# A change to a kernel

A Trainium2 kernel in Tile. Each change is traced through the code before it is run; then its result is given, and at the end why.

## The inputs

From the reference program:

~~~python
D_MODEL = 1024
BATCH = 1
SEQ = 1024
DEPTH = 2
DEC_BATCH = 8
DEC_SEQ = 1
PAST_LEN = 8192
PAGE_SIZE = 128
N_EVEN = (DEPTH + 1) // 2
N_ODD = DEPTH // 2
EPS = 1e-6
A_WIDTH = D_MODEL
A_HEAD_DIM = 64
A_HEADS = A_WIDTH // A_HEAD_DIM
A_GROUPS = 2
A_STATE = 128
A_CONV = 4
A_CONV_DIM = A_WIDTH + 2 * A_GROUPS * A_STATE
SSD_CHUNK = 128
B_WIDTH = D_MODEL
B_CHUNK = 128
B_GROUPS = B_WIDTH // 128
C_WIDTH = D_MODEL
C_CONV = 31
D_WIDTH = D_MODEL
D_HEADS = 16
D_BLOCK = D_WIDTH // D_HEADS
D_CONV = 4
LRU_C = 8.0
EVEN_IN = 2 * A_WIDTH + 2 * A_GROUPS * A_STATE + A_HEADS + 3 * B_WIDTH
EVEN_MIX = A_WIDTH + B_WIDTH
EVEN_SPLITS = [A_WIDTH, A_WIDTH + A_CONV_DIM, A_WIDTH + A_CONV_DIM + A_HEADS,
               A_WIDTH + A_CONV_DIM + A_HEADS + B_WIDTH,
               A_WIDTH + A_CONV_DIM + A_HEADS + 2 * B_WIDTH]
ODD_IN = 3 * C_WIDTH + 2 * D_WIDTH
ODD_MIX = C_WIDTH + D_WIDTH
ODD_SPLITS = [C_WIDTH, 2 * C_WIDTH, 3 * C_WIDTH, 3 * C_WIDTH + D_WIDTH]
~~~

The reference program's inputs, by name, type and shape:

~~~text
x_prompt: float32 [1, 1024, 1024]
x_sample: float32 [8, 1, 1024]
state_ssm: float32 [1, 8, 16, 64, 128]
state_ssd_conv: float32 [1, 8, 3, 1536]
state_ccv: float32 [1, 8, 30, 1024]
state_lru_conv: float32 [1, 8, 3, 1024]
state_lru: float32 [1, 8, 1024]
norm_even: float32 [1, 1024]
w_in_even: float32 [1, 1024, 5648]
ssd_conv_w: float32 [1, 4, 1536]
ssd_conv_b: float32 [1, 1536]
ssd_dt_bias: float32 [1, 16]
ssd_a_log: float32 [1, 16]
ssd_d: float32 [1, 16]
ssd_norm: float32 [1, 1024]
gmlp_ln_g: float32 [1, 1024]
gmlp_ln_b: float32 [1, 1024]
gmlp_w_s: float32 [1, 8, 128, 128]
gmlp_b_s: float32 [1, 8, 128]
w_out_even: float32 [1, 2048, 1024]
norm_odd: float32 [1, 1024]
w_in_odd: float32 [1, 1024, 5120]
ccv_w: float32 [1, 31, 1024]
ccv_b: float32 [1, 1024]
ccv_ln_g: float32 [1, 1024]
ccv_ln_b: float32 [1, 1024]
lru_conv_w: float32 [1, 4, 1024]
lru_conv_b: float32 [1, 1024]
lru_wa: float32 [1, 16, 64, 64]
lru_ba: float32 [1, 1024]
lru_wx: float32 [1, 16, 64, 64]
lru_bx: float32 [1, 1024]
lru_lambda: float32 [1, 1024]
w_out_odd: float32 [1, 2048, 1024]
final_norm: float32 [1024]
~~~

## The kernel

This version passes the check below.

~~~python
from contextlib import ExitStack
import concourse.bass as bass
import concourse.tile as tile
from concourse import mybir
from concourse._compat import with_exitstack
from concourse.masks import make_identity
F32 = mybir.dt.float32
F32R = mybir.dt.float32r
AF = mybir.ActivationFunctionType
OP = mybir.AluOpType
P = 128
L = 1024
NS = 8
NT = L + NS
CH = NT // 3
NB = 8
NC = 8
EPS = 1e-6
NHEAP = 22
PROW = {}
_r = 0
for _n, _k in (("ssd_norm", 1), ("gmlp_ln_g", 1), ("gmlp_ln_b", 1), ("norm_odd", 1), ("ccv_w", 31), ("ccv_b", 1),
               ("ccv_ln_g", 1), ("ccv_ln_b", 1), ("lru_conv_w", 4), ("lru_conv_b", 1), ("lru_ba", 1), ("lru_bx", 1),
               ("lru_lambda", 1), ("ssd_d", 1), ("ssd_a_log", 1), ("ssd_conv_w", 4), ("ssd_conv_b", 1)):
    PROW[_n] = _r
    _r += _k
PR_ALL = _r
PROW["bc_w"] = _r
PROW["bc_b"] = _r + 4
PR_BC = _r + 5
S_SSD, S_LRUC, S_LRU, S_BC = 0, 24, 48, 56
SR_ALL, SR_BC = 56, 80
@with_exitstack
def tile_trunk(ctx, tc, a, o):
    nc = tc.nc
    V, S, T, G, SY = nc.vector, nc.scalar, nc.tensor, nc.gpsimd, nc.sync
    cp = ctx.enter_context(tc.tile_pool(name="cp", bufs=1))
    wp = ctx.enter_context(tc.tile_pool(name="wp", bufs=2))
    hp = ctx.enter_context(tc.tile_pool(name="hp", bufs=1))
    sp = ctx.enter_context(tc.tile_pool(name="sp", bufs=2))
    pm = ctx.enter_context(tc.tile_pool(name="pm", bufs=2, space=bass.MemoryType.PSUM))
    pside = ctx.enter_context(tc.tile_pool(name="pside", bufs=2, space=bass.MemoryType.PSUM))
    dp = ctx.enter_context(tc.tile_pool(name="dp", bufs=1, space=bass.MemoryType.DRAM))
    def heap(name, shape=None, dt=F32):
        return hp.tile(shape or [P, NT], dt, name=name, tag="heap", bufs=NHEAP)
    def ld(name, shape=None):
        return hp.tile(shape or [P, NT], F32, name=name, tag="ld", bufs=2)
    def mmp(name):
        return pm.tile([P, 3, 512], F32, name=name, tag="mm", bufs=2)
    def side(name):
        return pside.tile([P, 512], F32, name=name, tag="side", bufs=2)
    def dram(name, shape):
        return dp.tile(shape, F32, name=name, tag=name, bufs=1)
    def rowb(src, off, n, parts=P):
        return bass.AP(tensor=src.tensor, offset=src.offset + off, ap=[[0, parts], [1, n]])
    def v3(t):
        return t.rearrange("p (c n) -> p c n", c=3)
    ident = cp.tile([P, P], F32, name="ident")
    make_identity(nc, ident)
    tri = cp.tile([P, P], F32, name="tri")
    ones = cp.tile([P, P], F32, name="ones")
    V.memset(ones, 1.0)
    G.affine_select(out=tri, in_=ones, pattern=[[1, P]], compare_op=OP.is_ge, fill=0.0, base=0, channel_multiplier=-1)
    epsc = cp.tile([P, 1], F32, name="epsc")
    V.memset(epsc, EPS)
    hnh = cp.tile([P, NB, NT], F32R, name="hnh")
    hnl = cp.tile([P, NB, NT], F32R, name="hnl")
    xh_in = [hnh[:, k, :] for k in range(NB)]
    xl_in = [hnl[:, k, :] for k in range(NB)]
    def load_w(src, name):
        K, n = src.shape[0] // P, src.shape[1]
        raw = wp.tile([P, K, n], F32, name="wr_" + name, tag="wr")
        SY.dma_start(raw, src.rearrange("(k p) c -> p k c", p=P))
        wh = wp.tile([P, K, n], F32R, name="wh_" + name, tag="wh")
        S.copy(wh, raw)
        wl = wp.tile([P, K, n], F32R, name="wl_" + name, tag="wl")
        V.tensor_sub(wl, raw, wh.bitcast(F32))
        return wh, wl
    def unit(wh, wl, n0, xh, xl, name):
        ps = mmp("mm_" + name)
        K = len(xh)
        for c in range(3):
            for k in range(K):
                cs = slice(c * CH, (c + 1) * CH)
                w1, w2 = wh[:, k, n0:n0 + P], wl[:, k, n0:n0 + P]
                T.matmul(ps[:, c, :CH], w1, xh[k][:, cs], start=k == 0, stop=False)
                T.matmul(ps[:, c, :CH], w1, xl[k][:, cs], start=False, stop=False)
                T.matmul(ps[:, c, :CH], w2, xh[k][:, cs], start=False, stop=k == K - 1)
        return ps[:, :, :CH]
    def in_unit(w, col, name):
        wh, wl = load_w(w[:, col:col + P], name)
        return unit(wh, wl, 0, xh_in, xl_in, name)
    def split(src, name):
        h = heap("h_" + name, dt=F32R)
        S.copy(h, src)
        l = heap("l_" + name, dt=F32R)
        V.tensor_sub(l, src, h.bitcast(F32))
        return h, l
    def out_quarter(w, row0, mixes, res, name):
        outs = []
        for d in range(4):
            wh, wl = load_w(w[row0:row0 + 512, d * 256:(d + 1) * 256], f"{name}{d}")
            for e in range(2):
                j = 2 * d + e
                ps = unit(wh, wl, e * P, [m[0] for m in mixes], [m[1] for m in mixes], f"{name}{d}{e}")
                r = ld(f"r_{name}{j}")
                SY.dma_start(r, res[j])
                t = heap(f"ro_{name}{j}")
                V.tensor_add(v3(t), ps, v3(r))
                outs.append(t)
                yield j, t
    def run_quarter(w, row0, mixes, res, dst, name):
        for j, t in out_quarter(w, row0, mixes, res, name):
            SY.dma_start(dst[j], t)
    def rstd_bcast(s, n, name):
        ps = side("nst_" + name)
        for c in range(9):
            lo = c * P if c < 8 else NT - P
            T.matmul(ps[:, c:c + 1], s[:, lo:lo + P], ones[:, 0:1], start=True, stop=True)
        st = sp.tile([P, 9], F32, name="st_" + name, tag="nst")
        S.activation(st, ps[:, :9], AF.Sqrt, bias=epsc, scale=1.0 / n)
        V.reciprocal(st, st)
        R = heap("R_" + name)
        ps = mmp("nb_" + name)
        flat = ps.rearrange("p a b -> p (a b)")
        for c in range(9):
            lo, i0 = (c * P, 0) if c < 8 else (L, P - NS)
            T.matmul(flat[:, lo:lo + P - i0], st[:, c:c + 1].to_broadcast([P, P]), ident[:, i0:], start=True, stop=True)
        S.copy(R, flat[:, :NT])
        return R
    x_p, x_s = a["x_prompt"][0], a["x_sample"].rearrange("b t d -> (b t) d")
    w_in_e, w_out_e = a["w_in_even"][0], a["w_out_even"][0]
    w_in_o, w_out_o = a["w_in_odd"][0], a["w_out_odd"][0]
    gb = heap("gb", [P, L])
    S.dma_start(gb, rowb(a["norm_even"], 0, L))
    xts = []
    for c in range(9):
        n = P if c < 8 else NS
        xt = heap(f"xt{c}", [P, L])
        SY.dma_start(xt[:n], x_p[c * P:(c + 1) * P] if c < 8 else x_s)
        xts.append(xt)
    for c in range(9):
        n = P if c < 8 else NS
        xt = xts[c]
        xn = heap(f"xn{c}", [P, L])
        st = sp.tile([P, 1], F32, name=f"xst{c}", tag="xst")
        S.activation(xn[:n], xt[:n], AF.Square, accum_out=st[:n])
        S.activation(st[:n], st[:n], AF.Sqrt, bias=epsc[:n], scale=1.0 / L)
        V.reciprocal(st[:n], st[:n])
        V.scalar_tensor_tensor(xn[:n], xt[:n], st[:n], gb[:n], op0=OP.mult, op1=OP.mult)
        for q in range(2):
            ps = side(f"xnT{c}{q}")
            for i in range(4):
                j = q * 4 + i
                T.transpose(ps[:, i * P:i * P + n], xn[:n, j * P:(j + 1) * P], ident[:n, :n])
            src = ps.rearrange("p (i t) -> p i t", i=4)[:, :, :n]
            dh = hnh[:, q * 4:q * 4 + 4, c * P:c * P + n]
            S.copy(dh, src)
            V.tensor_sub(hnl[:, q * 4:q * 4 + 4, c * P:c * P + n], src, dh.bitcast(F32))
    ps_v = [None] * NB
    ZC, XC, DTC, UC, VC, GC = 0, 1024, 2560, 2576, 3600, 4624
    vg = []
    def v_unit(j):
        ps = in_unit(w_in_e, VC + j * P, f"v{j}")
        t = heap(f"vg{j}")
        S.activation(v3(t), ps, AF.Gelu_apprx_tanh)
        return t
    vg.append(v_unit(0))
    res0 = dram("res0", [NB, P, NT])
    for c in range(9):
        n = P if c < 8 else NS
        xo = heap(f"xo{c}", [P, NB, P])
        for q in range(2):
            ps = side(f"xT{c}{q}")
            for i in range(4):
                j = q * 4 + i
                T.transpose(ps[:, i * P:i * P + n], xts[c][:n, j * P:(j + 1) * P], ident[:n, :n])
            S.copy(xo[:, q * 4:q * 4 + 4, :n], ps.rearrange("p (i t) -> p i t", i=4)[:, :, :n])
        SY.dma_start(res0[:, :, c * P:c * P + n].rearrange("j p t -> p j t"), xo[:, :, :n])
    for j in range(1, 4):
        vg.append(v_unit(j))
    pr = heap("pr", [P, L])
    for name, r in PROW.items():
        if name in ("bc_w", "bc_b", "ssd_d", "ssd_a_log"):
            continue
        src = a[name]
        if name == "ssd_conv_w":
            S.dma_start(pr[r:r + 4], src[0, :, :L])
            S.dma_start(pr[PROW["bc_w"]:PROW["bc_w"] + 4, :512], src[0, :, L:])
        elif name == "ssd_conv_b":
            S.dma_start(pr[r:r + 1], src[:, :L])
            S.dma_start(pr[PROW["bc_b"]:PROW["bc_b"] + 1, :512], src[:, L:])
        elif len(src.shape) == 3:
            S.dma_start(pr[r:r + src.shape[1]], src[0])
        else:
            S.dma_start(pr[r:r + 1], src)
    hrow = sp.tile([2, 16], F32, name="hrow")
    S.dma_start(hrow[0:1], a["ssd_d"])
    S.dma_start(hrow[1:2], a["ssd_a_log"])
    hexp = heap("hexp", [2, 16, 64])
    V.tensor_copy(hexp, hrow[:, :, None].to_broadcast([2, 16, 64]))
    S.dma_start(pr[PROW["ssd_d"]:PROW["ssd_d"] + 2], hexp.rearrange("p h e -> p (h e)"))
    pc = cp.tile([P, NB, PR_BC], F32, name="pc")
    for q in range(2):
        R = PR_BC if q == 0 else PR_ALL
        ps = side(f"pct{q}")
        for i in range(4):
            j = q * 4 + i
            T.transpose(ps[:, i * P:i * P + R], pr[:R, j * P:(j + 1) * P], ident[:R, :R])
        V.tensor_copy(pc[:, q * 4:q * 4 + 4, :R], ps.rearrange("p (i t) -> p i t", i=4)[:, :, :R])
    def pcol(name, j, k=0):
        return pc[:, j, PROW[name] + k:PROW[name] + k + 1]
    sr = heap("sr", [P, L])
    ssc = a["state_ssd_conv"][0].rearrange("b k c -> (b k) c")
    S.dma_start(sr[S_SSD:S_SSD + 24], ssc[:, :L])
    S.dma_start(sr[S_LRUC:S_LRUC + 24], a["state_lru_conv"][0].rearrange("b k c -> (b k) c"))
    S.dma_start(sr[S_LRU:S_LRU + 8], a["state_lru"][0])
    S.dma_start(sr[S_BC:S_BC + 24, :512], ssc[:, L:])
    sc = cp.tile([P, NB, SR_BC], F32, name="sc")
    for q in range(2):
        R = SR_BC if q == 0 else SR_ALL
        ps = side(f"sct{q}")
        for i in range(4):
            j = q * 4 + i
            T.transpose(ps[:, i * P:i * P + R], sr[:R, j * P:(j + 1) * P], ident[:R, :R])
        V.tensor_copy(sc[:, q * 4:q * 4 + 4, :R], ps.rearrange("p (i t) -> p i t", i=4)[:, :, :R])
    for j in range(4, 8):
        vg.append(v_unit(j))
    wsr = ld("wsr", [P, NB, P])
    S.dma_start(wsr, a["gmlp_w_s"][0].rearrange("g t s -> t g s"))
    wsT = heap("wsT", [P, NB, P])
    for q in range(2):
        ps = side(f"wsT{q}")
        for i in range(4):
            T.transpose(ps[:, i * P:(i + 1) * P], wsr[:, q * 4 + i, :], ident)
        V.tensor_mul(wsT[:, q * 4:q * 4 + 4, :], ps.rearrange("p (i t) -> p i t", i=4),
                     tri[:, None, :].to_broadcast([P, 4, P]))
    bsb = ld("bsb", [P, NB, P])
    S.dma_start(bsb, rowb(a["gmlp_b_s"], 0, L).rearrange("p (g t) -> p g t", g=NB))
    biasT = heap("biasT", [P, NB, P])
    for q in range(2):
        ps = side(f"rs{q}")
        T.matmul(ps, ones, wsT[:, q * 4:q * 4 + 4, :].rearrange("p g t -> p (g t)"), start=True, stop=True)
        for i in range(4):
            g = q * 4 + i
            V.scalar_tensor_tensor(biasT[:, g, :], ps[:, i * P:(i + 1) * P], pcol("gmlp_ln_b", g), bsb[:, g, :],
                                   op0=OP.mult, op1=OP.add)
    w00 = cp.tile([P, NB], F32, name="w00")
    S.dma_start(w00, bass.AP(tensor=a["gmlp_w_s"].tensor, offset=a["gmlp_w_s"].offset, ap=[[0, P], [P * P, NB]]))
    gw = cp.tile([P, NB], F32, name="gw")
    V.tensor_mul(gw, w00, pc[:, :, PROW["gmlp_ln_g"]])
    vt = [heap(f"vt{c}", [P, L]) for c in range(8)]
    vs = heap("vs", [NS, L])
    for q in range(2):
        for c in range(9):
            n, lo = (P, c * P) if c < 8 else (NS, L)
            ps = side(f"vT{q}{c}")
            for i in range(4):
                T.transpose(ps[:n, i * P:(i + 1) * P], vg[q * 4 + i][:, lo:lo + n], ident)
            dst = (vt[c] if c < 8 else vs)[:, q * 512:(q + 1) * 512]
            if c % 2:
                S.copy(dst, ps[:n])
            else:
                V.tensor_copy(dst, ps[:n])
    for c in range(9):
        n = P if c < 8 else NS
        t = vt[c] if c < 8 else vs
        bst = sp.tile([P, 2, 6], F32, name=f"bst{c}", tag="bst")
        for q in range(2):
            V.bn_stats(bst[:n, q, :], t[:, q * 512:(q + 1) * 512])
        mv = sp.tile([P, 2], F32, name=f"mv{c}", tag="mv")
        V.bn_aggr(mv[:n], bst[:n])
        S.activation(mv[:n, 1:2], mv[:n, 1:2], AF.Sqrt, bias=epsc[:n])
        V.reciprocal(mv[:n, 1:2], mv[:n, 1:2])
        V.tensor_scalar(t, t, mv[:n, 0:1], mv[:n, 1:2], op0=OP.subtract, op1=OP.mult)
    lgb = ld("lgb", [NS, L])
    S.dma_start(lgb, rowb(a["gmlp_ln_g"], 0, L, NS))
    lbb = ld("lbb", [NS, L])
    S.dma_start(lbb, rowb(a["gmlp_ln_b"], 0, L, NS))
    V.tensor_mul(lgb, lgb, vs)
    V.tensor_add(lgb, lgb, lbb)
    SY.dma_start(o["gmlp_v_sample"].rearrange("a b t d -> (a b t) d"), lgb)
    def ug_block(g):
        pu = in_unit(w_in_e, UC + g * P, f"u{g}")
        u = heap(f"u{g}")
        S.activation(v3(u), pu, AF.Gelu_apprx_tanh)
        pg = in_unit(w_in_e, GC + g * P, f"g{g}")
        s = heap(f"sg{g}")
        S.activation(v3(s), pg, AF.Silu)
        V.tensor_mul(u, u, s)
        for q in range(2):
            ps = side(f"mx{g}{q}")
            for i in range(4):
                T.matmul(ps[:, i * P:(i + 1) * P], vt[q * 4 + i][:, g * P:(g + 1) * P], wsT[:, g, :], start=True, stop=True)
            V.scalar_tensor_tensor(s[:, q * 512:(q + 1) * 512].rearrange("p (i t) -> p i t", i=4),
                                   ps.rearrange("p (i t) -> p i t", i=4), pcol("gmlp_ln_g", g),
                                   biasT[:, g:g + 1, :].to_broadcast([P, 4, P]), op0=OP.mult, op1=OP.add)
        ps = side(f"mxs{g}")
        T.transpose(ps[:, :NS], vs[:, g * P:(g + 1) * P], ident[:NS, :NS])
        V.scalar_tensor_tensor(s[:, L:], ps[:, :NS], gw[:, g:g + 1], biasT[:, g, 0:1].to_broadcast([P, NS]),
                               op0=OP.mult, op1=OP.add)
        V.tensor_mul(u, u, s)
        return split(u, f"mb{g}")
    res1, res2, res3, res4 = (dram(f"res{i}", [NB, P, NT]) for i in (1, 2, 3, 4))
    mb = [ug_block(g) for g in range(4)]
    run_quarter(w_out_e, 1024, mb, res0, res1, "ob0")
    mb = [ug_block(g) for g in range(4, 8)]
    run_quarter(w_out_e, 1536, mb, res1, res2, "ob1")
    draw = heap("draw", [32, NT])
    raw = wp.tile([P, NB, 16], F32, name="wr_dt", tag="wr")
    SY.dma_start(raw, w_in_e[:, DTC:DTC + 16].rearrange("(k p) c -> p k c", p=P))
    whl = wp.tile([P, NB, 32], F32R, name="wh_dt", tag="wh")
    S.copy(whl[:, :, :16], raw)
    V.tensor_sub(whl[:, :, 16:], raw, whl[:, :, :16].bitcast(F32))
    ps = mmp("mm_dt")
    for c in range(3):
        for k in range(NB):
            cs = slice(c * CH, (c + 1) * CH)
            T.matmul(ps[:32, c, :CH], whl[:, k, :], xh_in[k][:, cs], start=k == 0, stop=False)
            T.matmul(ps[:16, c, :CH], whl[:, k, :16], xl_in[k][:, cs], start=False, stop=k == NB - 1)
    S.copy(v3(draw), ps[:32, :, :CH])
    sel = cp.tile([32, 16], F32, name="sel")
    V.tensor_add(sel, ident[:32, :16], ident[:32, 16:32])
    dtb = cp.tile([P, 16], F32, name="dtb")
    S.dma_start(dtb, rowb(a["ssd_dt_bias"], 0, 16))
    ea = cp.tile([P, 16], F32, name="ea")
    S.dma_start(ea, rowb(a["ssd_a_log"], 0, 16))
    S.activation(ea, ea, AF.Exp)
    def softplus(dst, t, n, name):
        tm = sp.tile([P, 4, n], F32, name="spt_" + name, tag="spt", bufs=1)
        e, s, s2, p = (tm[:, i, :] for i in range(4))
        V.scalar_tensor_tensor(e, t, -1.0, t, op0=OP.mult, op1=OP.max)
        S.activation(e, e, AF.Exp, scale=-1.0)
        V.tensor_scalar(s, e, 2.0, None, op0=OP.add)
        V.reciprocal(s, s)
        V.tensor_mul(s, s, e)
        V.tensor_mul(s2, s, s)
        V.tensor_scalar(p, s2, 1.0 / 15.0, None, op0=OP.mult)
        for q in (13.0, 11.0, 9.0, 7.0, 5.0, 3.0):
            V.scalar_tensor_tensor(p, p, 1.0 / q, s2, op0=OP.add, op1=OP.mult)
        V.scalar_tensor_tensor(p, p, 1.0, s, op0=OP.add, op1=OP.mult)
        V.tensor_scalar(e, t, 0.0, None, op0=OP.max)
        V.scalar_tensor_tensor(dst, p, 2.0, e, op0=OP.mult, op1=OP.add)
    dt = cp.tile([P, 144], F32, name="dt")
    ps = side("dtT")
    T.matmul(ps[:, 128:144], draw[:, :P], sel, start=True, stop=True)
    for c in range(9):
        n, lo = (P, c * P) if c < 8 else (NS, L)
        T.matmul(ps[:n, c * 16:(c + 1) * 16], draw[:, lo:lo + n], sel, start=True, stop=True)
    dtr = sp.tile([P, 144], F32, name="dtr", bufs=1)
    V.tensor_add(dtr.rearrange("p (c h) -> p c h", h=16), ps[:, :144].rearrange("p (c h) -> p c h", h=16),
                 dtb[:, None, :].to_broadcast([P, 9, 16]))
    softplus(dt, dtr, 144, "dt")
    dA = cp.tile([P, 128], F32, name="dA")
    V.scalar_tensor_tensor(dA.rearrange("p (c h) -> p c h", h=16), dt[:, :128].rearrange("p (c h) -> p c h", h=16), -1.0,
                           ea[:, None, :].to_broadcast([P, 8, 16]), op0=OP.mult, op1=OP.mult)
    csv = cp.tile([P, 128], F32, name="csv")
    dec = cp.tile([P, 128], F32, name="dec")
    dtot = cp.tile([P, 128], F32, name="dtot")
    ps = side("cs")
    T.matmul(ps[:, :128], tri, dA, start=True, stop=True)
    T.matmul(ps[:, 128:256], ones, dA, start=True, stop=True)
    V.tensor_copy(csv, ps[:, :128])
    V.tensor_sub(dec, ps[:, 128:256], csv)
    S.activation(dec, dec, AF.Exp)
    S.activation(dtot, ps[:, 128:256], AF.Exp)
    csT = heap("csT", [16, 8, P])
    for q in range(2):
        ps = side(f"csT{q}")
        for i in range(4):
            c = q * 4 + i
            T.matmul(ps[:16, i * P:(i + 1) * P], dA[:, c * 16:(c + 1) * 16], tri, start=True, stop=True)
        S.copy(csT[:, q * 4:q * 4 + 4, :], ps[:16].rearrange("p (i t) -> p i t", i=4))
    csd = dram("csd", [8, 16, P])
    SY.dma_start(csd.rearrange("c h l -> h c l"), csT)
    def conv4(rw, dst, w, bcol, srow, j, name):
        pw, pb = PROW[w], PROW[bcol]
        col = lambda k: pc[:, j, pw + k:pw + k + 1]
        S.activation(dst, rw, AF.Identity, bias=pc[:, j, pb:pb + 1], scale=col(3))
        for k in range(3):
            d = 3 - k
            V.scalar_tensor_tensor(dst[:, d:L], rw[:, :L - d], col(k), dst[:, d:L], op0=OP.mult, op1=OP.add)
        st = sc[:, j, srow:srow + 24].rearrange("p (b k) -> p k b", k=3)
        for k in range(3):
            V.scalar_tensor_tensor(dst[:, L:], st[:, k, :], col(k), dst[:, L:], op0=OP.mult, op1=OP.add)
    def tail_rows(t, lo, n, name, *outs):
        ps = side("tl_" + name)
        T.transpose(ps[:n, :P], t[:, lo:lo + n], ident)
        rows = sp.tile([38, P], F32, name="rows_" + name, tag="rows", bufs=3)
        S.copy(rows[:n], ps[:n, :P])
        i = 0
        for dst in outs:
            m = dst.shape[0]
            SY.dma_start(dst, rows[i:i + m])
            i += m
    def x_unit(col, j, bc, dst, name):
        ps = in_unit(w_in_e, XC + col, name)
        rw = heap(f"rw_{name}")
        S.copy(v3(rw), ps)
        conv4(rw, dst, "bc_w" if bc else "ssd_conv_w", "bc_b" if bc else "ssd_conv_b", S_BC if bc else S_SSD, j, name)
        S.activation(dst, dst, AF.Silu)
        tail_rows(rw, L - 3, 11, name, o["ssd_conv_prompt"][0, 0, :, col:col + P], o["ssd_conv_sample"][0, :, 2, col:col + P])
    SY.dma_start(o["ssd_conv_sample"][0, :, 0:2, :], a["state_ssd_conv"][0, :, 1:3, :])
    Bm, Cm, xy = [None, None], [None, None], [None] * 8
    bcs = dram("bcs", [4, NS, P])
    def bc_unit(g):
        Bm[g] = heap(f"B{g}")
        x_unit(1024 + g * P, g, True, Bm[g], f"B{g}")
        Cm[g] = heap(f"C{g}")
        x_unit(1280 + g * P, 2 + g, True, Cm[g], f"C{g}")
        ps = side(f"bcs{g}")
        T.transpose(ps[:NS, :P], Bm[g][:, L:], ident)
        T.transpose(ps[:NS, P:2 * P], Cm[g][:, L:], ident)
        t = sp.tile([NS, 2, P], F32, name=f"bcr{g}", tag="bcr", bufs=1)
        V.tensor_copy(t, ps[:NS, :2 * P].rearrange("p (i t) -> p i t", i=2))
        SY.dma_start(bcs[2 * g:2 * g + 2].rearrange("i b n -> b i n"), t)
    def ssd_group(g):
        h0 = g * 8
        st = heap(f"S{g}", [P, 2, 512])
        for c in range(NC):
            cs = slice(c * P, (c + 1) * P)
            tg = f"{g}_{c}"
            hs = c * 16 + h0
            cb_b = ld("csb" + tg, [P, 8, P])
            SY.dma_start(cb_b, rowb(csd, (c * 16 + h0) * P, 8 * P).rearrange("p (h l) -> p h l", h=8))
            px = side("px" + tg)
            for i in range(4):
                T.transpose(px[:, i * P:(i + 1) * P], xy[g * 4 + i][:, cs], ident)
            xx = heap("xx" + tg, [P, 2, 8, 64])
            V.tensor_mul(xx[:, 0], px.rearrange("p (h e) -> p h e", h=8), dt[:, hs:hs + 8, None].to_broadcast([P, 8, 64]))
            V.tensor_mul(xx[:, 1], xx[:, 0], dec[:, hs:hs + 8, None].to_broadcast([P, 8, 64]))
            pb = side("pb" + tg)
            T.transpose(pb[:, :P], Bm[g][:, cs], ident)
            T.matmul(pb[:, P:2 * P], Bm[g][:, cs], Cm[g][:, cs], start=True, stop=True)
            bt = sp.tile([P, P], F32, name="bt" + tg, tag="bt")
            S.copy(bt, pb[:, :P])
            cbm = sp.tile([P, P], F32, name="cbm" + tg, tag="cbm")
            V.tensor_mul(cbm, pb[:, P:2 * P], tri)
            if c:
                ce = heap("ce" + tg, [P, 8, P])
                S.activation(ce, cb_b, AF.Exp)
                V.tensor_mul(ce, ce, Cm[g][:, None, cs].to_broadcast([P, 8, P]))
            for h in range(8):
                V.tensor_scalar(cb_b[:, h, :], cb_b[:, h, :], csv[:, hs + h:hs + h + 1], 0.0, op0=OP.subtract, op1=OP.min)
            S.activation(cb_b, cb_b, AF.Exp)
            V.tensor_mul(cb_b, cb_b, cbm[:, None, :].to_broadcast([P, 8, P]))
            py = side("py" + tg)
            for h in range(8):
                r0 = (h % 2) * 64
                dst = py[r0:r0 + 64, (h // 2) * P:(h // 2 + 1) * P]
                T.matmul(dst, xx[:, 0, h, :], cb_b[:, h, :], start=True, stop=c == 0)
                if c:
                    T.matmul(dst, st[:, c % 2, h * 64:(h + 1) * 64], ce[:, h, :], start=False, stop=True)
            for i in range(4):
                j = g * 4 + i
                V.scalar_tensor_tensor(xy[j][:, cs], xy[j][:, cs], pcol("ssd_d", j), py[:, i * P:(i + 1) * P],
                                       op0=OP.mult, op1=OP.add)
            pn = side("pn" + tg)
            T.matmul(pn, bt, xx[:, 1].rearrange("p h e -> p (h e)"), start=True, stop=True)
            nw = st[:, (c + 1) % 2, :]
            if c == 0:
                S.copy(nw, pn)
            else:
                V.tensor_mul(nw.rearrange("p (h e) -> p h e", h=8), st[:, c % 2, :].rearrange("p (h e) -> p h e", h=8),
                             dtot[:, hs:hs + 8, None].to_broadcast([P, 8, 64]))
                V.tensor_add(nw, nw, pn)
        pf = side(f"pf{g}")
        for i in range(4):
            T.transpose(pf[:, i * P:(i + 1) * P], st[:, 0, i * P:(i + 1) * P], ident)
        so = heap(f"so{g}", [P, 4, P])
        S.copy(so, pf.rearrange("p (i n) -> p i n", i=4))
        SY.dma_start(o["ssm_prompt"][0, 0, h0:h0 + 8].rearrange("(i h) p n -> (h p) i n", h=2), so)
    dtc = cp.tile([P, NB, NS], F32, name="dtc")
    dAc = cp.tile([P, NB, NS], F32, name="dAc")
    def sample_dt():
        ps = side("dtc")
        dx = heap("dx", [NS, 16, 64])
        V.tensor_copy(dx, dt[:NS, 128:144, None].to_broadcast([NS, 16, 64]))
        dx = dx.rearrange("p h e -> p (h e)")
        for j in range(NB):
            T.matmul(ps[:, j * NS:(j + 1) * NS], dx[:, j * P:(j + 1) * P], ident[:NS, :NS], start=True, stop=True)
        V.tensor_copy(dtc, ps[:, :64].rearrange("p (j b) -> p j b", j=NB))
        eac = sp.tile([P, NB], F32, name="eac")
        S.activation(eac, pc[:, :, PROW["ssd_a_log"]], AF.Exp)
        V.scalar_tensor_tensor(dAc, dtc, -1.0, eac[:, :, None].to_broadcast([P, NB, NS]), op0=OP.mult, op1=OP.mult)
        S.activation(dAc, dAc, AF.Exp)
    def ssd_sample(g):
        bb = heap(f"bb{g}", [P, NS, P])
        SY.dma_start(bb, rowb(bcs, 2 * g * NS * P, NS * P).rearrange("p (b n) -> p b n", b=NS))
        cb = heap(f"cbb{g}", [P, NS, P])
        SY.dma_start(cb, rowb(bcs, (2 * g + 1) * NS * P, NS * P).rearrange("p (b n) -> p b n", b=NS))
        for i in range(4):
            j = g * 4 + i
            h = ld(f"h0_{j}", [P, NS, P])
            SY.dma_start(h, a["state_ssm"][0, :, 2 * j:2 * j + 2].rearrange("b h p n -> (h p) b n"))
            xd = sp.tile([P, 2, NS], F32, name=f"xds{j}", tag="xds")
            V.tensor_mul(xd[:, 0], xy[j][:, L:], dtc[:, j, :])
            V.tensor_mul(h, h, dAc[:, j, :, None].to_broadcast([P, NS, P]))
            t = heap(f"hb{j}", [P, NS, P])
            V.tensor_mul(t, bb, xd[:, 0, :, None].to_broadcast([P, NS, P]))
            V.tensor_add(h, h, t)
            SY.dma_start(o["ssm_sample"][0, :, 2 * j:2 * j + 2].rearrange("b h p n -> (h p) b n"), h)
            V.tensor_mul(t, h, cb)
            V.tensor_reduce(xd[:, 1], t, axis=mybir.AxisListType.X, op=OP.add)
            V.scalar_tensor_tensor(xy[j][:, L:], xy[j][:, L:], pcol("ssd_d", j), xd[:, 1], op0=OP.mult, op1=OP.add)
    sample_dt()
    for g in range(2):
        bc_unit(g)
        for i in range(4):
            j = g * 4 + i
            xy[j] = heap(f"x{j}")
            x_unit(j * P, j, False, xy[j], f"x{j}")
        ssd_sample(g)
        ssd_group(g)
    def z_block(j):
        ps = in_unit(w_in_e, ZC + j * P, f"z{j}")
        t = heap(f"sz{j}")
        S.activation(v3(t), ps, AF.Silu)
        V.tensor_mul(xy[j], xy[j], t)
        S.activation(t, xy[j], AF.Square)
        return t
    ma = [None, None]
    for g in range(2):
        acc = None
        for i in range(4):
            t = z_block(g * 4 + i)
            if acc is None:
                acc = t
            else:
                V.tensor_add(acc, acc, t)
        R = rstd_bcast(acc, 512, f"ga{g}")
        ms = []
        for i in range(4):
            j = g * 4 + i
            V.scalar_tensor_tensor(xy[j], xy[j], pcol("ssd_norm", j), R, op0=OP.mult, op1=OP.mult)
            ms.append(split(xy[j], f"ma{j}"))
        ma[g] = ms
    run_quarter(w_out_e, 0, ma[0], res2, res3, "oa0")
    acc, xT2 = None, []
    for j, t in out_quarter(w_out_e, 512, ma[1], res3, "oa1"):
        SY.dma_start(res4[j], t)
        xT2.append(t)
        sq = heap(f"sq{j}")
        S.activation(sq, t, AF.Square)
        if acc is None:
            acc = sq
        else:
            V.tensor_add(acc, acc, sq)
    R = rstd_bcast(acc, 1024, "odd")
    for j in range(NB):
        V.scalar_tensor_tensor(xT2[j], xT2[j], pcol("norm_odd", j), R, op0=OP.mult, op1=OP.mult)
        S.copy(hnh[:, j, :], xT2[j])
        V.tensor_sub(hnl[:, j, :], xT2[j], hnh[:, j, :].bitcast(F32))
    GAC, GBC, GCC, XDC, GDC = 0, 1024, 2048, 3072, 4096
    ctok = dram("ctok", [NT, L])
    SY.dma_start(o["ccv_sample"][0, :, 0:29, :], a["state_ccv"][0, :, 1:30, :])
    def c_block(j):
        pb = in_unit(w_in_o, GBC + j * P, f"gb{j}")
        sb = heap(f"sb{j}")
        S.activation(v3(sb), pb, AF.Sigmoid)
        pa = in_unit(w_in_o, GAC + j * P, f"ga{j}")
        V.tensor_mul(v3(sb), pa, v3(sb))
        js = slice(j * P, (j + 1) * P)
        tail_rows(sb, L - 30, 38, f"cc{j}", o["ccv_prompt"][0, 0, :, js], o["ccv_sample"][0, :, 29, js])
        return sb
    def conv31(j, gl):
        w = lambda k: pcol("ccv_w", j, k)
        c = heap(f"c{j}")
        S.activation(c, gl, AF.Identity, bias=pcol("ccv_b", j), scale=w(30))
        for k in range(29, -1, -1):
            d = 30 - k
            V.scalar_tensor_tensor(c[:, d:L], gl[:, :L - d], w(k), c[:, d:L], op0=OP.mult, op1=OP.add)
        rows = sp.tile([120, 2, P], F32, name=f"ccs{j}", tag="ccs", bufs=1)
        SY.dma_start(rows, a["state_ccv"][0, :, :, j * P:(j + 1) * P].rearrange("(i b) k c -> (b k) i c", i=2))
        ps = side(f"ccsT{j}")
        for i in range(2):
            T.transpose(ps[:, i * 120:(i + 1) * 120], rows[:, i, :], ident[:120, :120])
        pr_ = sp.tile([P, NS, 30], F32, name=f"ccp{j}", tag="ccp", bufs=1)
        V.tensor_mul(pr_, ps[:, :240].rearrange("p (b k) -> p b k", k=30),
                     pc[:, j:j + 1, PROW["ccv_w"]:PROW["ccv_w"] + 30].to_broadcast([P, NS, 30]))
        rd = sp.tile([P, NS], F32, name=f"ccr{j}", tag="ccr")
        V.tensor_reduce(rd, pr_, axis=mybir.AxisListType.X, op=OP.add)
        V.tensor_add(c[:, L:], c[:, L:], rd)
        stg = heap(f"cs{j}", [P, NB, P])
        for q in range(2):
            ps = side(f"cT{j}{q}")
            for i in range(4):
                T.transpose(ps[:, i * P:(i + 1) * P], c[:, (q * 4 + i) * P:(q * 4 + i + 1) * P], ident)
            S.copy(stg[:, q * 4:q * 4 + 4, :], ps.rearrange("p (i t) -> p i t", i=4))
        SY.dma_start(ctok[:L, j * P:(j + 1) * P].rearrange("(i p) c -> p i c", p=P), stg)
        ps = side(f"cTs{j}")
        T.transpose(ps[:NS, :P], c[:, L:], ident)
        stg = sp.tile([NS, P], F32, name=f"css{j}", tag="css")
        S.copy(stg, ps[:NS, :P])
        SY.dma_start(ctok[L:, j * P:(j + 1) * P], stg)
    cvec = cp.tile([P, NB, 2], F32, name="cvec")
    nl = sp.tile([P, NB], F32, name="nl")
    V.tensor_scalar(nl, pc[:, :, PROW["lru_lambda"]], -1.0, None, op0=OP.mult)
    spl = sp.tile([P, NB], F32, name="spl")
    softplus(spl, nl, NB, "lam")
    V.tensor_scalar(cvec[:, :, 0], spl, -8.0, None, op0=OP.mult)
    V.tensor_scalar(cvec[:, :, 1], spl, 8.0, None, op0=OP.mult)
    SY.dma_start(o["lru_conv_sample"][0, :, 0:2, :], a["state_lru_conv"][0, :, 1:3, :])
    def d_block(j):
        ps = in_unit(w_in_o, XDC + j * P, f"xd{j}")
        rw = heap(f"rwd{j}")
        S.copy(v3(rw), ps)
        js = slice(j * P, (j + 1) * P)
        tail_rows(rw, L - 3, 11, f"lc{j}", o["lru_conv_prompt"][0, 0, :, js], o["lru_conv_sample"][0, :, 2, js])
        xc = heap(f"xc{j}")
        conv4(rw, xc, "lru_conv_w", "lru_conv_b", S_LRUC, j, f"d{j}")
        bd = sp.tile([P, 2, P], F32, name=f"bd{j}", tag="bd")
        V.memset(bd, 0.0)
        for m, wn in enumerate(("lru_wa", "lru_wx")):
            for e in range(2):
                SY.dma_start(bd[e * 64:(e + 1) * 64, m, e * 64:(e + 1) * 64], a[wn][0, 2 * j + e])
        gates = []
        for m, bn in enumerate(("lru_ba", "lru_bx")):
            pg = mmp(f"gt{j}{m}")
            for c in range(3):
                T.matmul(pg[:, c, :CH], bd[:, m, :], xc[:, c * CH:(c + 1) * CH], start=True, stop=True)
            t = rw if m == 0 else heap(f"gi{j}")
            S.activation(v3(t), pg[:, :, :CH], AF.Sigmoid, bias=pcol(bn, j))
            gates.append(t)
        r, gi = gates
        V.tensor_mul(gi, gi, xc)
        av = xc
        S.activation(av, r, AF.Exp, scale=cvec[:, j, 0:1])
        S.activation(r, r, AF.Tanh, scale=cvec[:, j, 1:2])
        sq = heap(f"asq{j}")
        S.activation(sq, av, AF.Square)
        V.scalar_tensor_tensor(r, sq, 1.0, r, op0=OP.add, op1=OP.mult)
        S.activation(r, r, AF.Sqrt)
        V.tensor_mul(gi, gi, r)
        hv = sq
        V.tensor_tensor_scan(hv[:, :L], av[:, :L], gi[:, :L], 0.0, op0=OP.mult, op1=OP.add)
        V.tensor_mul(hv[:, L:], av[:, L:], sc[:, j, S_LRU:S_LRU + NS])
        V.tensor_add(hv[:, L:], hv[:, L:], gi[:, L:])
        tail_rows(hv, L - 1, 9, f"lh{j}", o["lru_prompt"][0, :, js], o["lru_sample"][0, :, js])
        pg = in_unit(w_in_o, GDC + j * P, f"gd{j}")
        S.activation(v3(r), pg, AF.Silu)
        V.tensor_mul(hv, hv, r)
        return split(hv, f"md{j}")
    res5, res6 = dram("res5", [NB, P, NT]), dram("res6", [NB, P, NT])
    for j in range(8):
        conv31(j, c_block(j))
    md = [d_block(j) for j in range(4)]
    run_quarter(w_out_o, 1024, md, res4, res5, "od0")
    md = [d_block(j) for j in range(4, 8)]
    run_quarter(w_out_o, 1536, md, res5, res6, "od1")
    sgc = []
    for j in range(8):
        ps = in_unit(w_in_o, GCC + j * P, f"gc{j}")
        t = heap(f"sgc{j}")
        S.activation(v3(t), ps, AF.Silu)
        sgc.append(t)
    cnT = [None] * 8
    for q in range(3):
        cts = range(q * 4, q * 4 + 4) if q < 2 else [8]
        cn = []
        for c in cts:
            n = P if c < 8 else NS
            t = heap(f"cn{c}", [P, L])
            SY.dma_start(t[:n], ctok[c * P:c * P + n])
            bst = sp.tile([P, 2, 6], F32, name=f"cbst{c}", tag="bst")
            for e in range(2):
                V.bn_stats(bst[:n, e, :], t[:n, e * 512:(e + 1) * 512])
            mv = sp.tile([P, 2], F32, name=f"cmv{c}", tag="mv")
            V.bn_aggr(mv[:n], bst[:n])
            S.activation(mv[:n, 1:2], mv[:n, 1:2], AF.Sqrt, bias=epsc[:n])
            V.reciprocal(mv[:n, 1:2], mv[:n, 1:2])
            V.tensor_scalar(t[:n], t[:n], mv[:n, 0:1], mv[:n, 1:2], op0=OP.subtract, op1=OP.mult)
            cn.append(t)
        for j in range(8):
            n = 512 if q < 2 else NS
            ps = side(f"cnT{j}{q}")
            for i, t in enumerate(cn):
                m = P if q < 2 else NS
                T.transpose(ps[:, i * P:i * P + m], t[:m, j * P:(j + 1) * P], ident[:m, :m])
            yc = heap(f"yc{j}{q}", [P, 512])
            S.activation(yc[:, :n], ps[:, :n], AF.Silu, bias=pcol("ccv_ln_b", j), scale=pcol("ccv_ln_g", j))
            V.tensor_mul(sgc[j][:, q * 512:q * 512 + n], sgc[j][:, q * 512:q * 512 + n], yc[:, :n])
    mc = [split(sgc[j], f"mc{j}") for j in range(4)]
    res7 = dram("res7", [NB, P, NT])
    run_quarter(w_out_o, 0, mc, res6, res7, "oc0")
    mc = [split(sgc[j], f"mc{j}") for j in range(4, 8)]
    fb = heap("fb", [P, L])
    S.dma_start(fb, rowb(a["final_norm"], 0, L))
    xT3 = [t for _, t in out_quarter(w_out_o, 512, mc, res7, "oc1")]
    for c in range(9):
        n, lo = (P, c * P) if c < 8 else (NS, L)
        ps = mmp(f"fT{c}")
        flat = ps.rearrange("p a b -> p (a b)")
        for j in range(8):
            T.transpose(flat[:n, j * P:(j + 1) * P], xT3[j][:, lo:lo + n], ident)
        y = heap(f"y{c}", [P, L])
        st = sp.tile([P, 1], F32, name=f"fst{c}", tag="xst")
        S.activation(y[:n], flat[:n, :L], AF.Square, accum_out=st[:n])
        S.activation(st[:n], st[:n], AF.Sqrt, bias=epsc[:n], scale=1.0 / L)
        V.reciprocal(st[:n], st[:n])
        V.scalar_tensor_tensor(y[:n], flat[:n, :L], st[:n], fb[:n], op0=OP.mult, op1=OP.mult)
        SY.dma_start(o["y_prompt"][0, c * P:(c + 1) * P] if c < 8 else o["y_sample"].rearrange("b t d -> (b t) d"), y[:n])
_INS = ['x_prompt', 'x_sample', 'state_ssm', 'state_ssd_conv', 'state_ccv', 'state_lru_conv', 'state_lru',
        'norm_even', 'w_in_even', 'ssd_conv_w', 'ssd_conv_b', 'ssd_dt_bias', 'ssd_a_log', 'ssd_d', 'ssd_norm',
        'gmlp_ln_g', 'gmlp_ln_b', 'gmlp_w_s', 'gmlp_b_s', 'w_out_even',
        'norm_odd', 'w_in_odd', 'ccv_w', 'ccv_b', 'ccv_ln_g', 'ccv_ln_b',
        'lru_conv_w', 'lru_conv_b', 'lru_wa', 'lru_ba', 'lru_wx', 'lru_bx', 'lru_lambda', 'w_out_odd', 'final_norm']
_OUTS = [('y_prompt', (1, 1024, 1024)), ('y_sample', (8, 1, 1024)), ('ssm_prompt', (1, 1, 16, 64, 128)),
         ('ssm_sample', (1, 8, 16, 64, 128)), ('ssd_conv_prompt', (1, 1, 3, 1536)), ('ssd_conv_sample', (1, 8, 3, 1536)),
         ('gmlp_v_sample', (1, 8, 1, 1024)), ('ccv_prompt', (1, 1, 30, 1024)), ('ccv_sample', (1, 8, 30, 1024)),
         ('lru_conv_prompt', (1, 1, 3, 1024)), ('lru_conv_sample', (1, 8, 3, 1024)), ('lru_prompt', (1, 1, 1024)),
         ('lru_sample', (1, 8, 1024))]
def kernel(**inputs):
    import numpy as np
    import concourse.bacc as bacc
    from concourse.bass_utils import run_bass_kernel_spmd
    nc = bacc.Bacc("TRN2", target_bir_lowering=False, num_devices=1)
    arrays, a, o = {}, {}, {}
    for name in _INS:
        v = np.ascontiguousarray(inputs[name])
        arrays[f"in_{name}_dram"] = v
        src = nc.dram_tensor(f"in_{name}_dram", v.shape, mybir.dt.from_np(v.dtype), kind="ExternalInput").ap()
        a[name] = src.rearrange("(o d) -> o d", o=1) if len(v.shape) == 1 else src
    for i, (name, shape) in enumerate(_OUTS):
        o[name] = nc.dram_tensor(f"out_{i}_dram", shape, F32, kind="ExternalOutput").ap()
    with tile.TileContext(nc) as tc:
        tile_trunk(tc, a, o)
    r = run_bass_kernel_spmd(nc, [arrays], core_ids=[0])
    return tuple(r.results[0][f"out_{i}_dram"] for i in range(len(_OUTS)))
~~~

## The check

Each version is built for the chip and then run in the instruction-level simulator with its race detector on. The run must end, and the outputs must be finite and agree with the reference within bounds. A version can fail by a data race, a semaphore race, a deadlock, NaN or inf, wrong values, a read of memory that it has not written, or a refusal by the build. The simulator fills memory that was never written with NaN and refuses most reads of bytes that still belong to an earlier tile. Tile gives a tile its slot at its first write; tiles of one tag take their slots in the order in which the code first writes them, while other ready work may be reordered; a deadlock over slots is found when the kernel is built. The race detector takes semaphore waits and drains, with what follows from them, as order. Queue order serves between TensorE's matmuls and transposes, except in the row-tile case below; on another engine it does not order a compute instruction's write after an earlier compute instruction's read, whatever the distance. It also counts as data races, when nothing orders them, two engines on one PSUM bank and 32-partition quadrant, reads included; two matmuls from different row tiles of one tiling mode into one bank and quadrant; and two Pool instructions in which different Q7 cores both read or both write the same 16 partitions, the cores being counted from each operand's start partition. A wait on an engine's compute instruction covers its earlier compute instructions. Most reads of SBUF or PSUM bytes last written under another tensor's name are refused, padding included.

## Change 1, to the kernel above

~~~diff
--- before.py
+++ after.py
@@ -16,7 +16,8 @@
 NB = 8
 NC = 8
 EPS = 1e-6
-NHEAP = 22
+WPRI = 600
+NHEAP = 19
 PROW = {}
 _r = 0
 for _n, _k in (("ssd_norm", 1), ("gmlp_ln_g", 1), ("gmlp_ln_b", 1), ("norm_odd", 1), ("ccv_w", 31), ("ccv_b", 1),
@@ -43,6 +44,10 @@
     dp = ctx.enter_context(tc.tile_pool(name="dp", bufs=1, space=bass.MemoryType.DRAM))
     def heap(name, shape=None, dt=F32):
         return hp.tile(shape or [P, NT], dt, name=name, tag="heap", bufs=NHEAP)
+    def aux(name, shape=None):
+        return hp.tile(shape or [P, NT], F32, name=name, tag="aux", bufs=2)
+    def auy(name, shape=None):
+        return hp.tile(shape or [P, NT], F32, name=name, tag="auy", bufs=2)
     def ld(name, shape=None):
         return hp.tile(shape or [P, NT], F32, name=name, tag="ld", bufs=2)
     def mmp(name):
@@ -58,9 +63,11 @@
     ident = cp.tile([P, P], F32, name="ident")
     make_identity(nc, ident)
     tri = cp.tile([P, P], F32, name="tri")
-    ones = cp.tile([P, P], F32, name="ones")
-    V.memset(ones, 1.0)
-    G.affine_select(out=tri, in_=ones, pattern=[[1, P]], compare_op=OP.is_ge, fill=0.0, base=0, channel_multiplier=-1)
+    one1 = cp.tile([P, 1], F32, name="one1")
+    V.memset(one1, 1.0)
+    ones = one1.to_broadcast([P, P])
+    V.memset(tri, 1.0)
+    G.affine_select(out=tri, in_=tri, pattern=[[1, P]], compare_op=OP.is_ge, fill=0.0, base=0, channel_multiplier=-1)
     epsc = cp.tile([P, 1], F32, name="epsc")
     V.memset(epsc, EPS)
     hnh = cp.tile([P, NB, NT], F32R, name="hnh")
@@ -69,12 +76,13 @@
     xl_in = [hnl[:, k, :] for k in range(NB)]
     def load_w(src, name):
         K, n = src.shape[0] // P, src.shape[1]
-        raw = wp.tile([P, K, n], F32, name="wr_" + name, tag="wr")
-        SY.dma_start(raw, src.rearrange("(k p) c -> p k c", p=P))
-        wh = wp.tile([P, K, n], F32R, name="wh_" + name, tag="wh")
-        S.copy(wh, raw)
-        wl = wp.tile([P, K, n], F32R, name="wl_" + name, tag="wl")
-        V.tensor_sub(wl, raw, wh.bitcast(F32))
+        with tc.high_priority(WPRI):
+            raw = wp.tile([P, K, n], F32, name="wr_" + name, tag="wr")
+            SY.dma_start(raw, src.rearrange("(k p) c -> p k c", p=P))
+            wh = wp.tile([P, K, n], F32R, name="wh_" + name, tag="wh")
+            S.copy(wh, raw)
+            wl = wp.tile([P, K, n], F32R, name="wl_" + name, tag="wl")
+            V.tensor_sub(wl, raw, wh.bitcast(F32))
         return wh, wl
     def unit(wh, wl, n0, xh, xl, name):
         ps = mmp("mm_" + name)
@@ -90,18 +98,19 @@
     def in_unit(w, col, name):
         wh, wl = load_w(w[:, col:col + P], name)
         return unit(wh, wl, 0, xh_in, xl_in, name)
-    def split(src, name):
-        h = heap("h_" + name, dt=F32R)
+    def split(src, name, k=None):
+        h = heap("h_" + name, dt=F32R) if k is None else hnh[:, k, :]
         S.copy(h, src)
-        l = heap("l_" + name, dt=F32R)
+        l = heap("l_" + name, dt=F32R) if k is None else hnl[:, k, :]
         V.tensor_sub(l, src, h.bitcast(F32))
         return h, l
     def out_quarter(w, row0, mixes, res, name):
         outs = []
-        for d in range(4):
-            wh, wl = load_w(w[row0:row0 + 512, d * 256:(d + 1) * 256], f"{name}{d}")
-            for e in range(2):
-                j = 2 * d + e
+        nb = 8 // len(mixes)
+        for d in range(8 // nb):
+            wh, wl = load_w(w[row0:row0 + len(mixes) * P, d * nb * P:(d + 1) * nb * P], f"{name}{d}")
+            for e in range(nb):
+                j = nb * d + e
                 ps = unit(wh, wl, e * P, [m[0] for m in mixes], [m[1] for m in mixes], f"{name}{d}{e}")
                 r = ld(f"r_{name}{j}")
                 SY.dma_start(r, res[j])
@@ -116,7 +125,7 @@
         ps = side("nst_" + name)
         for c in range(9):
             lo = c * P if c < 8 else NT - P
-            T.matmul(ps[:, c:c + 1], s[:, lo:lo + P], ones[:, 0:1], start=True, stop=True)
+            T.matmul(ps[:, c:c + 1], s[:, lo:lo + P], one1, start=True, stop=True)
         st = sp.tile([P, 9], F32, name="st_" + name, tag="nst")
         S.activation(st, ps[:, :9], AF.Sqrt, bias=epsc, scale=1.0 / n)
         V.reciprocal(st, st)
@@ -282,10 +291,10 @@
     SY.dma_start(o["gmlp_v_sample"].rearrange("a b t d -> (a b t) d"), lgb)
     def ug_block(g):
         pu = in_unit(w_in_e, UC + g * P, f"u{g}")
-        u = heap(f"u{g}")
+        u = aux(f"u{g}")
         S.activation(v3(u), pu, AF.Gelu_apprx_tanh)
         pg = in_unit(w_in_e, GC + g * P, f"g{g}")
-        s = heap(f"sg{g}")
+        s = auy(f"sg{g}")
         S.activation(v3(s), pg, AF.Silu)
         V.tensor_mul(u, u, s)
         for q in range(2):
@@ -347,7 +356,7 @@
     for c in range(9):
         n, lo = (P, c * P) if c < 8 else (NS, L)
         T.matmul(ps[:n, c * 16:(c + 1) * 16], draw[:, lo:lo + n], sel, start=True, stop=True)
-    dtr = sp.tile([P, 144], F32, name="dtr", bufs=1)
+    dtr = aux("dtr", [P, 144])
     V.tensor_add(dtr.rearrange("p (c h) -> p c h", h=16), ps[:, :144].rearrange("p (c h) -> p c h", h=16),
                  dtb[:, None, :].to_broadcast([P, 9, 16]))
     softplus(dt, dtr, 144, "dt")
@@ -383,10 +392,12 @@
         st = sc[:, j, srow:srow + 24].rearrange("p (b k) -> p k b", k=3)
         for k in range(3):
             V.scalar_tensor_tensor(dst[:, L:], st[:, k, :], col(k), dst[:, L:], op0=OP.mult, op1=OP.add)
+    def rowt(name):
+        return sp.tile([38, P], F32, name=name, tag="rows", bufs=3)
     def tail_rows(t, lo, n, name, *outs):
         ps = side("tl_" + name)
         T.transpose(ps[:n, :P], t[:, lo:lo + n], ident)
-        rows = sp.tile([38, P], F32, name="rows_" + name, tag="rows", bufs=3)
+        rows = rowt("rows_" + name)
         S.copy(rows[:n], ps[:n, :P])
         i = 0
         for dst in outs:
@@ -411,9 +422,10 @@
         ps = side(f"bcs{g}")
         T.transpose(ps[:NS, :P], Bm[g][:, L:], ident)
         T.transpose(ps[:NS, P:2 * P], Cm[g][:, L:], ident)
-        t = sp.tile([NS, 2, P], F32, name=f"bcr{g}", tag="bcr", bufs=1)
-        V.tensor_copy(t, ps[:NS, :2 * P].rearrange("p (i t) -> p i t", i=2))
-        SY.dma_start(bcs[2 * g:2 * g + 2].rearrange("i b n -> b i n"), t)
+        for i in range(2):
+            t = rowt(f"bcr{g}{i}")
+            V.tensor_copy(t[:NS], ps[:NS, i * P:(i + 1) * P])
+            SY.dma_start(bcs[2 * g + i], t[:NS])
     def ssd_group(g):
         h0 = g * 8
         st = heap(f"S{g}", [P, 2, 512])
@@ -426,7 +438,7 @@
             px = side("px" + tg)
             for i in range(4):
                 T.transpose(px[:, i * P:(i + 1) * P], xy[g * 4 + i][:, cs], ident)
-            xx = heap("xx" + tg, [P, 2, 8, 64])
+            xx = aux("xx" + tg, [P, 2, 8, 64])
             V.tensor_mul(xx[:, 0], px.rearrange("p (h e) -> p h e", h=8), dt[:, hs:hs + 8, None].to_broadcast([P, 8, 64]))
             V.tensor_mul(xx[:, 1], xx[:, 0], dec[:, hs:hs + 8, None].to_broadcast([P, 8, 64]))
             pb = side("pb" + tg)
@@ -437,7 +449,7 @@
             cbm = sp.tile([P, P], F32, name="cbm" + tg, tag="cbm")
             V.tensor_mul(cbm, pb[:, P:2 * P], tri)
             if c:
-                ce = heap("ce" + tg, [P, 8, P])
+                ce = auy("ce" + tg, [P, 8, P])
                 S.activation(ce, cb_b, AF.Exp)
                 V.tensor_mul(ce, ce, Cm[g][:, None, cs].to_broadcast([P, 8, P]))
             for h in range(8):
@@ -496,7 +508,7 @@
             xd = sp.tile([P, 2, NS], F32, name=f"xds{j}", tag="xds")
             V.tensor_mul(xd[:, 0], xy[j][:, L:], dtc[:, j, :])
             V.tensor_mul(h, h, dAc[:, j, :, None].to_broadcast([P, NS, P]))
-            t = heap(f"hb{j}", [P, NS, P])
+            t = auy(f"hb{j}", [P, NS, P])
             V.tensor_mul(t, bb, xd[:, 0, :, None].to_broadcast([P, NS, P]))
             V.tensor_add(h, h, t)
             SY.dma_start(o["ssm_sample"][0, :, 2 * j:2 * j + 2].rearrange("b h p n -> (h p) b n"), h)
@@ -533,11 +545,10 @@
         for i in range(4):
             j = g * 4 + i
             V.scalar_tensor_tensor(xy[j], xy[j], pcol("ssd_norm", j), R, op0=OP.mult, op1=OP.mult)
-            ms.append(split(xy[j], f"ma{j}"))
+            ms.append(split(xy[j], f"ma{j}", None if g == 0 else i))
         ma[g] = ms
-    run_quarter(w_out_e, 0, ma[0], res2, res3, "oa0")
     acc, xT2 = None, []
-    for j, t in out_quarter(w_out_e, 512, ma[1], res3, "oa1"):
+    for j, t in out_quarter(w_out_e, 0, ma[0] + ma[1], res2, "oa"):
         SY.dma_start(res4[j], t)
         xT2.append(t)
         sq = heap(f"sq{j}")
@@ -570,7 +581,7 @@
         for k in range(29, -1, -1):
             d = 30 - k
             V.scalar_tensor_tensor(c[:, d:L], gl[:, :L - d], w(k), c[:, d:L], op0=OP.mult, op1=OP.add)
-        rows = sp.tile([120, 2, P], F32, name=f"ccs{j}", tag="ccs", bufs=1)
+        rows = ld(f"ccs{j}", [120, 2, P])
         SY.dma_start(rows, a["state_ccv"][0, :, :, j * P:(j + 1) * P].rearrange("(i b) k c -> (b k) i c", i=2))
         ps = side(f"ccsT{j}")
         for i in range(2):
@@ -590,9 +601,9 @@
         SY.dma_start(ctok[:L, j * P:(j + 1) * P].rearrange("(i p) c -> p i c", p=P), stg)
         ps = side(f"cTs{j}")
         T.transpose(ps[:NS, :P], c[:, L:], ident)
-        stg = sp.tile([NS, P], F32, name=f"css{j}", tag="css")
-        S.copy(stg, ps[:NS, :P])
-        SY.dma_start(ctok[L:, j * P:(j + 1) * P], stg)
+        stg = rowt(f"css{j}")
+        S.copy(stg[:NS], ps[:NS, :P])
+        SY.dma_start(ctok[L:, j * P:(j + 1) * P], stg[:NS])
     cvec = cp.tile([P, NB, 2], F32, name="cvec")
     nl = sp.tile([P, NB], F32, name="nl")
     V.tensor_scalar(nl, pc[:, :, PROW["lru_lambda"]], -1.0, None, op0=OP.mult)
@@ -680,13 +691,10 @@
             yc = heap(f"yc{j}{q}", [P, 512])
             S.activation(yc[:, :n], ps[:, :n], AF.Silu, bias=pcol("ccv_ln_b", j), scale=pcol("ccv_ln_g", j))
             V.tensor_mul(sgc[j][:, q * 512:q * 512 + n], sgc[j][:, q * 512:q * 512 + n], yc[:, :n])
-    mc = [split(sgc[j], f"mc{j}") for j in range(4)]
-    res7 = dram("res7", [NB, P, NT])
-    run_quarter(w_out_o, 0, mc, res6, res7, "oc0")
-    mc = [split(sgc[j], f"mc{j}") for j in range(4, 8)]
+    mc = [split(sgc[j], f"mc{j}", j) for j in range(8)]
     fb = heap("fb", [P, L])
     S.dma_start(fb, rowb(a["final_norm"], 0, L))
-    xT3 = [t for _, t in out_quarter(w_out_o, 512, mc, res7, "oc1")]
+    xT3 = [t for _, t in out_quarter(w_out_o, 0, mc, res6, "oc")]
     for c in range(9):
         n, lo = (P, c * P) if c < 8 else (NS, L)
         ps = mmp(f"fT{c}")
~~~

### Trace

1. The hunks in order.
 - Constants: `WPRI = 600` is new, and `NHEAP` goes from 22 to 19.
 - New helpers `aux` and `auy`: tags "aux" and "auy", two [P, NT] slots each.
 - `ones` [P,P] becomes `one1` [P,1], with `ones` a broadcast view of it. `tri` is memset and then masked in place.
 - `load_w`: the same six lines under `tc.high_priority(WPRI)`.
 - `split` gains `k`, which selects a slice of `hnh`/`hnl` instead of two heap tiles.
 - `out_quarter`: the weight block is sized by `len(mixes)`.
 - `rstd_bcast`: the rhs is `one1`.
 - `ug_block`: `u` goes to aux and `s` to auy.
 - `dtr` goes to aux.
 - `rowt` holds the "rows" tag, now also used for bcr (split in two) and css.
 - `xx` goes to aux; `ce` and `hb` go to auy.
 - The even output uses eight mixes at once ("oa"), with group 1 in hnh/hnl slices 0..3.
 - `ccs` goes to ld.
 - The odd C output uses eight mixes in hnh/hnl ("oc"); res7 is gone.

2. Space is close, so it is added in bytes per partition, with 32-byte padding.
 - Before, large pools: heap 22*4128 = 90816, ld 8256, hnh+hnl 66048, wp 3*2*4096 = 24576. Together 189696.
 - Before, cp: ident/tri/ones 1536, epsc 32, pc 8*58*4 = 1856, sc 2560, w00+gw 64, sel+dtb+ea 192, dt 576, dA/csv/dec/dtot 2048, dtc+dAc 512, cvec 64. Together 9440.
 - Before, sp: nst 128, xst 64, hrow 128, bst 128, mv 64, spt 2304, dtr 576, rows 1536, bcr 1024, bt+cbm 2048, eac 64, xds 128, ccs 1024, ccp 960, ccr 64, css 1024, nl+spl 128, bd 2048. Together 13440.
 - The total is 212576, against about 212,800.
 - After: 19+2+2 = 23 big slots, +4128. Removed: ones to one1 480, dtr 576, bcr 1024, ccs 1024, css 1024, which is 4128. The net is zero and about 250 bytes remain. A twentieth heap slot would not fit, so 19 is a tight choice and the live counts need checking.

3. `ones` as a step-0 operand. `T.matmul(ps, ones, wsT...)` takes it as the stationary operand, and `st[:, c:c+1].to_broadcast([P, P])` already stands in that place in `rstd_bcast`. In the partition dimension the view still steps one row, as the Trainium skill's SBUF page demands of dim 0. `one1` is written by `V.memset(one1, 1.0)` before any read. The in-place `tri` mask reads and writes each element at its own place, after a memset that Tile orders. Nothing fails here.

4. Weight shapes. With K = 4, nb = 2 and n = 256, a row is 4 KiB. With K = 8, nb = 1 and n = 128, a row is again 4 KiB. `for d in range(8 // nb)` gives 4 or 8 trips and j covers 0..7 either way, so the "wr" slots keep their size.

5. Heap slots up to the v stage. During the first loop gb, nine xt and rotating xn are live, about 12 with vg0. At the first write of vt7, vg0..7 (8), wsT and biasT (2) and vt0..7 (8) are live: 8+2+8 = 18. pr, sr, hexp, gb and xo have had their last readers by then, and those readers need no later heap tile. The last of the stage's tiles, vs, is first written after the last transposes that read vg0..3, so the stage fits with one slot to spare. vg0..3 can leave after q=0 and vg4..7 after q=1.

6. `mb = [ug_block(g) for g in range(4)]`. On entry wsT, biasT, vt0..7 and vs are live, 11 tiles. Each trip adds h_mb and l_mb through `split(u, f"mb{g}")`, where k is None and so both are heap: 13, 15, 17, 19. u and s no longer count, since they are aux/auy with two slots each. After g=3 the heap is full: 11 + 8 = 19.

7. Next is `run_quarter(w_out_e, 1024, mb, res0, res1, "ob0")`. Its generator runs `t = heap(f"ro_{name}{j}")` and `V.tensor_add(v3(t), ps, v3(r))`. ro_ob00 would be the twentieth live heap tile. Which of the 19 can leave before that add?
 - The mb tiles are read by all eight units, since every j uses all four mixes. Unit 2 needs a "mm" PSUM slot (two slots of three banks). That slot is released only when unit 0's `ps` has been read, which is done by the very add that waits for a slot. So the mb tiles stay.
 - vt, wsT, biasT and vs are read by `ug_block(4)` to `ug_block(7)`, up to `wsT[:, g, :]` and `vs[:, g * P:...]` at g=7. They leave only after g=7.

8. Could later work run ahead and free them? ug_block(4) and (5) might compute u and s in the aux/auy slots, mm PSUM permitting. u6, however, needs the aux slot of u4, whose last reader is `V.tensor_sub(l, src, ...)` in `split`. That line writes l_mb4, a heap tile, and heap tiles are first written in code order, so ro_ob00 comes before h_mb4. The heap is full in any case. Raised priority in `load_w` concerns only the wr/wh/wl tags and releases no heap tile. The cycle is closed: ro_ob00 waits for an mb or vt slot, and both wait on instructions behind ro_ob00.

9. The earlier constant, for comparison. With 22 slots the same point holds 19 tiles after u3 and s3 leave, so three slots remain for ro. The change moved two transient tiles out of the tag but cut three slots, and the ro tiles stayed in the heap. That explains the difference.

10. Remaining places, briefly.
 - hnh slices 0..3 are overwritten for group 1 after the last z unit has read them, a dependence Tile tracks. They are rewritten with xT2 only after "oa" has finished reading.
 - The "oc" mixes overwrite hnh after the gc units.
 - bcr is written and read on `t[:NS]` only, and css likewise.
 - `bcs[2*g+i]` has the same [NS, P] shape as the tile slice.
 - None of these is met before ob0.

11. The finding that ranks first is the slot demand at ob0: 20 live heap tiles against 19 slots. It follows from the printed lines on every schedule and would be found while the kernel is built. Space fits by about 250 bytes, so a refusal for lack of room is not expected ahead of it. The forecast is a deadlock over heap slots at the first `ro_ob0` tile.

Verdict before the run: it deadlocks (chance of passing: 4 in 100).

### Result

The version deadlocked.

~~~text
DeadlockException: Deadlock detected!
Tile bd2_9697 (needed by I-9698, InstMemset from kernel.py::624) is waiting for a slot of tag 'bd' of pool 'sp' (bufs=2); all of that tag's slots are held by bd0_9269, bd1_9483.
Tile r_ob02_2218 (needed by I-2219, InstDMACopy from kernel.py::116) is waiting for a slot of tag 'ld' of pool 'hp' (bufs=2); all of that tag's slots are held by r_ob00_2128, r_ob01_2170.
Tile mm_ob010_2181 (needed by I-2182, InstMatmult from kernel.py::94) is waiting for a slot of tag 'mm' of pool 'pm' (bufs=2); all of that tag's slots are held by mm_ob000_2091, mm_ob001_2133.
Tile mxs4_2620 (needed by I-2621, InstMatmult from kernel.py::308) is waiting for a slot of tag 'side' of pool 'pside' (bufs=2); all of that tag's slots are held by mx40_2608, mx41_2614.
Tile ro_ob00_2130 (needed by I-2131, InstTensorTensor from kernel.py::118) is waiting for a slot of tag 'heap' of pool 'hp' (bufs=19); all of that tag's slots are held by biasT_1136, h_mb0_1532, h_mb1_1715, h_mb2_1898, h_mb3_2081, l_mb0_1534, l_mb1_1717, l_mb2_1900, l_mb3_2083, vs_1161, vt0_1153, vt1_1154, vt2_1155, vt3_1156, vt4_1157, vt5_1158, vt6_1159, vt7_1160, wsT_1121.
Tile wh_ob03_2357 (needed by I-2358, InstTensorCopy from kernel.py::83) is waiting for a slot of tag 'wh' of pool 'wp' (bufs=2); all of that tag's slots are held by wh_ob01_2177, wh_ob02_2267.
Tile wr_g4_2526 (needed by I-2527, InstDMACopy from kernel.py::81) is waiting for a slot of tag 'wr' of pool 'wp' (bufs=2); all of that tag's slots are held by wr_ob03_2355, wr_u4_2445.
If the tiles on a line above must be live at the same time, raise bufs= for their tag or give some of them another tag.
  line 734, in kernel: with tile.TileContext(nc) as tc:
~~~

## Trying a fix

Steps 7 and 8 already found this fault. The heap line of the message shows it: ro_ob00 waits for one of bufs=19, held by wsT, biasT, vs, vt0 to vt7 and the eight h_mb/l_mb tiles. A repair must give the short-lived ro tiles of `run_quarter` slots outside "heap".

~~~diff
--- before.py
+++ after.py
@@ -105,5 +105,5 @@
         V.tensor_sub(l, src, h.bitcast(F32))
         return h, l
-    def out_quarter(w, row0, mixes, res, name):
+    def out_quarter(w, row0, mixes, res, name, mk=heap):
         outs = []
         nb = 8 // len(mixes)
@@ -115,10 +115,10 @@
                 r = ld(f"r_{name}{j}")
                 SY.dma_start(r, res[j])
-                t = heap(f"ro_{name}{j}")
+                t = mk(f"ro_{name}{j}")
                 V.tensor_add(v3(t), ps, v3(r))
                 outs.append(t)
                 yield j, t
     def run_quarter(w, row0, mixes, res, dst, name):
-        for j, t in out_quarter(w, row0, mixes, res, name):
+        for j, t in out_quarter(w, row0, mixes, res, name, aux):
             SY.dma_start(dst[j], t)
     def rstd_bcast(s, n, name):
~~~

Each ro tile of ob0, ob1, od0 and od1 now takes one of two aux slots and leaves after its store; u4 follows without a cycle. The heap peaks at 19 before ob0. In "oa" it must hold at most 8 mixes, 7 outputs and 2 squares, 17 in all, since the eighth output is first written after the last unit's matmuls have read the mixes. No bytes are added. The remaining risk is a fault in the later stages that the deadlock hid, such as the reused hnh slices. Chance of passing: 87 in 100.

The patched version passed the check.

The run confirms that the two aux slots carry the `run_quarter` outputs and that 19 heap slots suffice for the rest; the patched version was not run on a chip. The patch cures the fault for the check and keeps the whole change. It adds a wait: u4 now waits in tag "aux" for the store of ro_ob06. The "must" before the patch is too strict: any repair serves that leaves the first ro tile a slot whose release does not wait behind it.

## Why change 1 failed

The deciding rule comes from the check's statement: Tile gives a tile its slot at its first write, and tiles of one tag are first written in code order. A tile that finds its tag full needs a holder whose last use does not itself depend on that first write. With `NHEAP = 22` three slots were free at the first output of `ob0`, so the units could go on and release the mix tiles.

On a chip. The build stops while the instructions are being ordered, so no program exists and nothing reaches a chip.

The trace in hindsight. Steps 6 to 8 hold and decided the case. Step 8's doubt whether `ug_block(4)` could run ahead, "mm PSUM permitting", is settled: the second block's first unit in `ob0` is itself still waiting for a "mm" slot, and u4's unit comes behind it in that tag. The space sum of step 2 recounts correctly, and no run raised a space error. The trace did not count heap demand at "oa" and "oc"; the patched version keeps the output tiles there in the heap and passes, so 19 slots suffice for them.

To carry over. When a change cuts a tag's `bufs` or adds tiles to the tag, count the live tiles at each first write in it, above all where a consumer's output shares the tag with its still-needed inputs, and where the tag is full check whether anything that could free a slot stands behind that first write.
